# Reordered second-norm stage, with unsplit fp32 products for part of the first up-projection tile

A Trainium2 kernel in Tile, reviewed for correctness before it was run.

## The reference

~~~python
import jax, jax.numpy as jnp
from jax import lax
import numpy as np
D_MODEL = 2048
BATCH = 1
SEQ = 256
DEPTH = 1
NSA_HEADS = 8
NSA_GROUPS = 2
NSA_HPG = NSA_HEADS // NSA_GROUPS
NSA_HD = 128
CMP_LEN = 32
CMP_STRIDE = 16
CMP_HID = 256
SLC_LEN = 64
SLC_TOPK = 16
WINDOW = 512
Q_BLOCK = 128
ML_HEADS = 4
ML_DQK = 128
ML_DV = 256
ML_CHUNK = 64
ML_CONV = 4
D_FF = 5632
FFN_CONV = 3
ALPHA = (2 * DEPTH) ** 0.25
BETA = (8 * DEPTH) ** -0.25
LN_EPS = 1e-5
NEG_INF = -1e30
IN_SIZES = (NSA_HEADS * NSA_HD, 3 * 2 * NSA_GROUPS * NSA_HD, 3 * NSA_HEADS,
            2 * ML_HEADS * ML_DQK, ML_HEADS * ML_DV, 2 * ML_HEADS, ML_HEADS * ML_DV, 2 * D_MODEL)
IN_COLS = (NSA_HEADS * NSA_HD + 3 * 2 * NSA_GROUPS * NSA_HD + 3 * NSA_HEADS
           + 2 * ML_HEADS * ML_DQK + ML_HEADS * ML_DV + 2 * ML_HEADS + ML_HEADS * ML_DV + 2 * D_MODEL)
kernel_name = "nsa_mlstm_convffn_hybrid"
def layer_norm(x, gain=None, bias=None):
    xf = x.astype(jnp.float32)
    mu = jnp.mean(xf, axis=-1, keepdims=True)
    var = jnp.mean(jnp.square(xf - mu), axis=-1, keepdims=True)
    y = (xf - mu) * lax.rsqrt(var + LN_EPS)
    if gain is not None:
        y = y * gain.astype(jnp.float32) + bias.astype(jnp.float32)
    return y.astype(x.dtype)
def masked_softmax(s, mask):
    p = jax.nn.softmax(jnp.where(mask, s, NEG_INF), axis=-1)
    return jnp.where(mask, p, 0.0)
def causal_dwconv(x, w, b):
    k, ch = w.shape
    y = lax.conv_general_dilated(x, w[:, None, :].astype(x.dtype), window_strides=(1,),
                                 padding=[(k - 1, 0)], dimension_numbers=('NWC', 'WIO', 'NWC'),
                                 feature_group_count=ch)
    return y + b.astype(x.dtype)
def compress_blocks(k, pe, w1, w2):
    b, s, g, hd = k.shape
    n_ch = s // CMP_STRIDE
    r = CMP_LEN // CMP_STRIDE
    ch = k.reshape(b, n_ch, CMP_STRIDE, g, hd)
    blocks = jnp.concatenate([ch[:, j:n_ch - r + 1 + j] for j in range(r)], axis=2)
    blocks = blocks + pe[None, None, :, None, :].astype(k.dtype)
    flat = blocks.transpose(0, 1, 3, 2, 4).reshape(b, n_ch - r + 1, g, CMP_LEN * hd)
    return jax.nn.gelu(flat @ w1) @ w2
def nsa_attention(q, kv, gate_raw, cmp_pe, cmp_w1, cmp_w2):
    b, s, _ = q.shape
    q = q.reshape(b, s, NSA_GROUPS, NSA_HPG, NSA_HD)
    kv = kv.reshape(b, s, 3, 2, NSA_GROUPS, NSA_HD)
    gates = jax.nn.sigmoid(gate_raw).reshape(b, s, NSA_GROUPS, NSA_HPG, 3)
    scale = NSA_HD ** -0.5
    kc = compress_blocks(kv[:, :, 0, 0], cmp_pe[0], cmp_w1[0], cmp_w2[0])
    vc = compress_blocks(kv[:, :, 0, 1], cmp_pe[1], cmp_w1[1], cmp_w2[1])
    n_cmp = kc.shape[1]
    n_slc = s // SLC_LEN
    ks = kv[:, :, 1, 0].reshape(b, n_slc, SLC_LEN, NSA_GROUPS, NSA_HD).transpose(0, 3, 1, 2, 4)
    vs = kv[:, :, 1, 1].reshape(b, n_slc, SLC_LEN, NSA_GROUPS, NSA_HD).transpose(0, 3, 1, 2, 4)
    pad = ((0, 0), (WINDOW, 0), (0, 0), (0, 0))
    kw = jnp.pad(kv[:, :, 2, 0], pad)
    vw = jnp.pad(kv[:, :, 2, 1], pad)
    c_start = jnp.arange(n_cmp) * CMP_STRIDE
    s_start = jnp.arange(n_slc) * SLC_LEN
    overlap = ((c_start[:, None] < s_start[None, :] + SLC_LEN)
               & (c_start[:, None] + CMP_LEN > s_start[None, :])).astype(jnp.float32)
    n_sel = min(SLC_TOPK, n_slc)
    n_blk = s // Q_BLOCK
    q_blocks = q.reshape(b, n_blk, Q_BLOCK, NSA_GROUPS, NSA_HPG, NSA_HD).swapaxes(0, 1)
    g_blocks = gates.reshape(b, n_blk, Q_BLOCK, NSA_GROUPS, NSA_HPG, 3).swapaxes(0, 1)
    bidx = jnp.arange(b)[:, None, None, None]
    gidx = jnp.arange(NSA_GROUPS)[None, :, None, None]
    slc_ids = jnp.arange(n_slc)
    def block(args):
        blk, qb, gb = args
        t = blk * Q_BLOCK + jnp.arange(Q_BLOCK)
        s_c = jnp.einsum('bqghd,bngd->bghqn', qb, kc, preferred_element_type=jnp.float32) * scale
        mask_c = (c_start + CMP_LEN - 1)[None, :] <= t[:, None]
        p_c = masked_softmax(s_c, mask_c)
        o_c = jnp.einsum('bghqn,bngd->bqghd', p_c, vc)
        imp = jnp.sum(p_c, axis=2) @ overlap
        cur = t // SLC_LEN
        forced = (slc_ids[None, :] == 0) | (slc_ids[None, :] == cur[:, None]) | (slc_ids[None, :] == cur[:, None] - 1)
        valid = s_start[None, :] <= t[:, None]
        score = jnp.where(forced, 1e6, jnp.where(valid, imp, -1.0))
        idx = lax.top_k(score, n_sel)[1]
        k_sel = ks[bidx, gidx, idx]
        v_sel = vs[bidx, gidx, idx].reshape(b, NSA_GROUPS, Q_BLOCK, n_sel * SLC_LEN, NSA_HD)
        s_s = jnp.einsum('bqghd,bgqnld->bghqnl', qb, k_sel, preferred_element_type=jnp.float32) * scale
        s_s = s_s.reshape(b, NSA_GROUPS, NSA_HPG, Q_BLOCK, n_sel * SLC_LEN)
        pos = idx[..., None] * SLC_LEN + jnp.arange(SLC_LEN)
        mask_s = (pos <= t[None, None, :, None, None]).reshape(b, NSA_GROUPS, 1, Q_BLOCK, n_sel * SLC_LEN)
        p_s = masked_softmax(s_s, mask_s)
        o_s = jnp.einsum('bghqm,bgqmd->bqghd', p_s, v_sel)
        kwb = lax.dynamic_slice_in_dim(kw, blk * Q_BLOCK, WINDOW + Q_BLOCK, axis=1)
        vwb = lax.dynamic_slice_in_dim(vw, blk * Q_BLOCK, WINDOW + Q_BLOCK, axis=1)
        kpos = blk * Q_BLOCK - WINDOW + jnp.arange(WINDOW + Q_BLOCK)
        mask_w = (kpos[None, :] <= t[:, None]) & (kpos[None, :] > t[:, None] - WINDOW) & (kpos[None, :] >= 0)
        s_w = jnp.einsum('bqghd,bkgd->bghqk', qb, kwb, preferred_element_type=jnp.float32) * scale
        p_w = masked_softmax(s_w, mask_w)
        o_w = jnp.einsum('bghqk,bkgd->bqghd', p_w, vwb)
        gbf = gb.astype(jnp.float32)
        return gbf[..., 0:1] * o_c + gbf[..., 1:2] * o_s + gbf[..., 2:3] * o_w
    out = lax.map(block, (jnp.arange(n_blk), q_blocks, g_blocks))
    return out.swapaxes(0, 1).reshape(b, s, NSA_HEADS * NSA_HD).astype(q.dtype)
def mlstm(qk, v, if_raw, o_raw, conv_w, conv_b, gate_b, norm_g):
    b, s, _ = qk.shape
    qk = jax.nn.silu(causal_dwconv(qk, conv_w, conv_b))
    q, k = jnp.split(qk, 2, axis=-1)
    gi = (if_raw + gate_b).astype(jnp.float32)
    i_pre = gi[..., :ML_HEADS]
    log_f = jax.nn.log_sigmoid(gi[..., ML_HEADS:])
    nc = s // ML_CHUNK
    def chunks(a, d):
        return a.reshape(b, nc, ML_CHUNK, ML_HEADS, d).transpose(1, 0, 3, 2, 4).astype(jnp.float32)
    def gchunks(a):
        return a.reshape(b, nc, ML_CHUNK, ML_HEADS).transpose(1, 0, 3, 2)
    qc = chunks(q, ML_DQK)
    kc = chunks(k, ML_DQK) * (ML_DQK ** -0.5)
    vc = chunks(v, ML_DV)
    causal = jnp.tril(jnp.ones((ML_CHUNK, ML_CHUNK), dtype=bool))
    def body(carry, xs):
        c_st, n_st, m_st = carry
        qt, kt, vt, ig, lf = xs
        bcum = jnp.cumsum(lf, axis=-1)
        dmat = jnp.where(causal, bcum[..., :, None] - bcum[..., None, :] + ig[..., None, :], NEG_INF)
        inter = bcum + m_st[..., None]
        m_t = jnp.maximum(inter, jnp.max(dmat, axis=-1))
        w_inter = jnp.exp(inter - m_t)
        smat = jnp.einsum('bhtd,bhsd->bhts', qt, kt) * jnp.exp(dmat - m_t[..., None])
        num = w_inter[..., None] * jnp.einsum('bhtd,bhvd->bhtv', qt, c_st) + jnp.einsum('bhts,bhsv->bhtv', smat, vt)
        den = w_inter * jnp.einsum('bhtd,bhd->bht', qt, n_st) + jnp.sum(smat, axis=-1)
        h = num / jnp.maximum(jnp.abs(den), jnp.exp(-m_t))[..., None]
        b_last = bcum[..., -1]
        a = b_last[..., None] - bcum + ig
        m_new = jnp.maximum(b_last + m_st, jnp.max(a, axis=-1))
        decay = jnp.exp(b_last + m_st - m_new)
        wa = jnp.exp(a - m_new[..., None])
        c_new = decay[..., None, None] * c_st + jnp.einsum('bhs,bhsv,bhsd->bhvd', wa, vt, kt)
        n_new = decay[..., None] * n_st + jnp.einsum('bhs,bhsd->bhd', wa, kt)
        return (c_new, n_new, m_new), h
    init = (jnp.zeros((b, ML_HEADS, ML_DV, ML_DQK), jnp.float32),
            jnp.zeros((b, ML_HEADS, ML_DQK), jnp.float32),
            jnp.zeros((b, ML_HEADS), jnp.float32))
    _, h = lax.scan(body, init, (qc, kc, vc, gchunks(i_pre), gchunks(log_f)))
    h = h.transpose(1, 0, 3, 2, 4).reshape(b, s, ML_HEADS, ML_DV)
    mu = jnp.mean(h, axis=-1, keepdims=True)
    var = jnp.mean(jnp.square(h - mu), axis=-1, keepdims=True)
    h = ((h - mu) * lax.rsqrt(var + LN_EPS)).reshape(b, s, ML_HEADS * ML_DV) * norm_g.astype(jnp.float32)
    return (h * jax.nn.sigmoid(o_raw.astype(jnp.float32))).astype(qk.dtype)
def token_mixer(h, w_in, cmp_pe, cmp_w1, cmp_w2, ml_conv_w, ml_conv_b, ml_gate_b, ml_norm_g,
                w_br_nsa, w_br_ml, w_o):
    proj = h @ w_in
    offs = np.cumsum(IN_SIZES)[:-1].tolist()
    nsa_q, nsa_kv, nsa_g, ml_qk, ml_v, ml_if, ml_o, merge_g = jnp.split(proj, offs, axis=-1)
    y_nsa = nsa_attention(nsa_q, nsa_kv, nsa_g, cmp_pe, cmp_w1, cmp_w2)
    y_ml = mlstm(ml_qk, ml_v, ml_if, ml_o, ml_conv_w, ml_conv_b, ml_gate_b, ml_norm_g)
    g_nsa, g_ml = jnp.split(jax.nn.sigmoid(merge_g), 2, axis=-1)
    merged = g_nsa * (y_nsa @ w_br_nsa) + g_ml * (y_ml @ w_br_ml)
    return merged @ w_o
def conv_ffn(h, w_up, conv_w, conv_b, w_down):
    a, g = jnp.split(h @ w_up, 2, axis=-1)
    a = causal_dwconv(a, conv_w, conv_b)
    return (jax.nn.silu(a) * g) @ w_down
def setup_inputs(seed: int = 0) -> dict:
    key = jax.random.key(seed)
    ks = jax.random.split(key, 24)
    def nrm(k, shape, scale):
        return jax.random.normal(k, shape, jnp.float32) * scale
    d = D_MODEL
    ml_qk_w = 2 * ML_HEADS * ML_DQK
    f_bias = jnp.linspace(3.0, 6.0, ML_HEADS)[None, :] + nrm(ks[9], (DEPTH, ML_HEADS), 0.1)
    i_bias = nrm(ks[10], (DEPTH, ML_HEADS), 0.1)
    return {
        "x": nrm(ks[0], (BATCH, SEQ, d), 1.0),
        "c": nrm(ks[1], (BATCH, d), 1.0),
        "w_ada": nrm(ks[2], (DEPTH, d, 6 * d), d ** -0.5),
        "b_ada": nrm(ks[3], (DEPTH, 6 * d), 0.01),
        "w_in": nrm(ks[4], (DEPTH, d, IN_COLS), d ** -0.5),
        "cmp_pe": nrm(ks[5], (DEPTH, 2, CMP_LEN, NSA_HD), 0.02),
        "cmp_w1": nrm(ks[6], (DEPTH, 2, CMP_LEN * NSA_HD, CMP_HID), (CMP_LEN * NSA_HD) ** -0.5),
        "cmp_w2": nrm(ks[7], (DEPTH, 2, CMP_HID, NSA_HD), CMP_HID ** -0.5),
        "ml_conv_w": nrm(ks[8], (DEPTH, ML_CONV, ml_qk_w), ML_CONV ** -0.5),
        "ml_conv_b": nrm(ks[11], (DEPTH, ml_qk_w), 0.01),
        "ml_gate_b": jnp.concatenate([i_bias, f_bias], axis=-1),
        "ml_norm_g": 1.0 + nrm(ks[12], (DEPTH, ML_HEADS * ML_DV), 0.02),
        "w_br_nsa": nrm(ks[13], (DEPTH, NSA_HEADS * NSA_HD, d), (NSA_HEADS * NSA_HD) ** -0.5),
        "w_br_ml": nrm(ks[14], (DEPTH, ML_HEADS * ML_DV, d), (ML_HEADS * ML_DV) ** -0.5),
        "w_o": nrm(ks[15], (DEPTH, d, d), BETA * d ** -0.5),
        "w_up": nrm(ks[16], (DEPTH, d, 2 * D_FF), d ** -0.5),
        "ffn_conv_w": nrm(ks[17], (DEPTH, FFN_CONV, D_FF), FFN_CONV ** -0.5),
        "ffn_conv_b": nrm(ks[18], (DEPTH, D_FF), 0.01),
        "w_down": nrm(ks[19], (DEPTH, D_FF, d), BETA * D_FF ** -0.5),
        "ln_g": 1.0 + nrm(ks[20], (DEPTH, 2, d), 0.02),
        "ln_b": nrm(ks[21], (DEPTH, 2, d), 0.01),
    }
def reference(x, c, w_ada, b_ada, w_in, cmp_pe, cmp_w1, cmp_w2, ml_conv_w, ml_conv_b, ml_gate_b,
              ml_norm_g, w_br_nsa, w_br_ml, w_o, w_up, ffn_conv_w, ffn_conv_b, w_down, ln_g, ln_b):
    c_act = jax.nn.silu(c)
    for l in range(DEPTH):
        mod = (c_act @ w_ada[l] + b_ada[l])[:, None, :]
        sh1, sc1, g1, sh2, sc2, g2 = jnp.split(mod, 6, axis=-1)
        h = layer_norm(x) * (1.0 + sc1) + sh1
        y = token_mixer(h, w_in[l], cmp_pe[l], cmp_w1[l], cmp_w2[l], ml_conv_w[l], ml_conv_b[l],
                        ml_gate_b[l], ml_norm_g[l], w_br_nsa[l], w_br_ml[l], w_o[l])
        x = layer_norm(ALPHA * x + g1 * y, ln_g[l, 0], ln_b[l, 0])
        h = layer_norm(x) * (1.0 + sc2) + sh2
        y = conv_ffn(h, w_up[l], ffn_conv_w[l], ffn_conv_b[l], w_down[l])
        x = layer_norm(ALPHA * x + g2 * y, ln_g[l, 1], ln_b[l, 1])
    return x
_drawn_inputs = setup_inputs
def setup_inputs(seed=0):
    import zlib
    import numpy as np
    out = dict(_drawn_inputs(seed))
    spreads = {}
    factors = {'b_ada': 6.782,
     'cmp_pe': 198.59,
     'ml_conv_b': 23.334,
     'ml_norm_g': 92.963,
     'ffn_conv_b': 22.893,
     'ln_b': 3.865}
    for name, (base, spread) in spreads.items():
        noise = np.random.default_rng([zlib.crc32(name.encode()), seed]).standard_normal(out[name].shape)
        drawn = base * np.exp(spread * noise) if base else spread * noise
        out[name] = __import__('jax').numpy.asarray(drawn.astype(out[name].dtype))
    for name, factor in factors.items():
        out[name] = (out[name] * factor).astype(out[name].dtype)
    return out
~~~

## The kernel before

This version passed the check below.

Parts that the change does not touch are left out, as marked.

~~~python
from contextlib import ExitStack
import concourse.bass as bass
import concourse.tile as tile
from concourse import mybir
from concourse._compat import with_exitstack
F32 = mybir.dt.float32
F32R = mybir.dt.float32r
AF = mybir.ActivationFunctionType
ALU = mybir.AluOpType
AX = mybir.AxisListType
PSUM = bass.MemoryType.PSUM
P = 128
S = 256
D = 2048
KD = D // P
H, G, HPG, HD = 8, 2, 4, 128
NCMP = 15
CMP_LEN, CMP_STRIDE = 32, 16
MH, MDV = 4, 256
DFF = 5632
KF = DFF // P
ALPHA = 2 ** 0.25
EPS = 1e-5
NEG = -1e30
SCALE = HD ** -0.5
NBLK = 24
NDOWN = 4 * 11
NEV = 100
GROUPS = (3, 6, 7)
STEPS = (((0, 1), (2, 3), (4,), (5,)), ((0, 1), (2, 3), (4, 5), (6,)))
PACE = ((28, 0.51), (54, 0.3), (96, 0.55))
FIRST = 2
HELD = 4
GR1, GR2 = 1.0, 0.5
UR = 0.5
NT2 = 8
RATES = (1.0, 0.75, 0.55)
WB = (7, 4, 4)
NU0, NU1 = 4, 1
NREST = 46
NIDLE = 12, 6
OFFB, OFFA, OFFN = (16, 48), 48, 64
MORD = (0, 2, 1, 3)
PTV = 2
YA = 2
ACOLS = 2596
AW = 392
A_MO, A_G, A_IF, A_V, A_MV = 0, 1024, 1048, 1056, 1568
(R_CW, R_CB, R_PE, R_NG, C_U, C_CADD, C_C01, C_SEL, C_ONE, R_N) = (
    0, 32, 40, 104, 112, 240, 272, 304, 336, 344)
R_ID, R_C, R_BADA, R_HEAD = 0, 128, 144, 240
R_FB, R_FN = 3 * KF, 4 * KF
# ... lines 53 to 64 left out
def build(ctx: ExitStack, tc: tile.TileContext, d, out, dbg=None):
# ... lines 66 to 70 left out
    p0 = ctx.enter_context(tc.tile_pool(name="p0", bufs=1))
    wp = ctx.enter_context(tc.tile_pool(name="wp", bufs=1))
    psm = ctx.enter_context(tc.tile_pool(name="psm", bufs=4, space=PSUM))
    psa = ctx.enter_context(tc.tile_pool(name="psa", bufs=4, space=PSUM))
    head = p0.tile([P, R_HEAD], F32, name="head")
    prm = cst = p0.tile([P, R_N], F32, name="prm")
    nc.sync.dma_start(head, d["head"])
    epsc = p0.tile([P, 1], F32, name="epsc")
    nc.vector.memset(epsc, EPS)
    modc = p0.tile([P, 6, KD], F32, name="modc")
    parts = p0.tile([P, 2, KD, 2], F32, name="parts")
    st0 = p0.tile([P, 4, 6], F32, name="st_0", tag="st", bufs=2)
    xt = p0.tile([P, 2, D], F32, name="xt", tag="t16")
# ... lines 84 to 89 left out
    def t2(shape, name, dt=F32):
        return p0.tile(shape, dt, name=name, tag="t2", bufs=NT2)
    def bank(pool, name, dt=F32):
        return pool.tile([P, 512], dt, name=name, tag="b")
    def load(src, after=None):
        n = src.shape[-1]
        t = wp.tile([P, 1024], F32, name="w", tag="w", bufs=WB[0])
# ... lines 97 to 101 left out
    def behind(ins, other):
        tc.add_manual_dep(ins.ins, other.ins.name, mybir.DependencyInfo(
            mybir.DependencyClass.NoSync, mybir.DependencyReason.DATA), reason="order")
    def halves(off):
        return [wp.tile([P, 1024 + OFFN], F32R, name=nm, tag=nm, bufs=b)[:, off:off + 1024]
                for nm, b in (("wh", WB[1]), ("wl", WB[2]))]
    def load_split(src, off=0, t=None, after=None):
        n = src.shape[-1]
        if t is None:
            t = load(src)
        wh, wl = halves(off)
        hi = nc.scalar.copy(wh[:, :n], t[:, :n])
        while moved:
            behind(moved.pop(0)(), hi)
        lows.append(nc.vector.tensor_sub(wl[:, :n], t[:, :n], wh[:, :n]))
        if after:
            behind(lows[-1], after)
# ... lines 119 to 127 left out
    def mm_b(ps, wh, wl, i, xt, k, start, stop):
        a, b = wh[:, i * P:(i + 1) * P], wl[:, i * P:(i + 1) * P]
        mm(ps, a, xt[:, k, 0, :], start, False)
        mm(ps, a, xt[:, k, 1, :], False, False)
        mm(ps, b, xt[:, k, 0, :], False, stop)
    def mm_a(ps, xt, k, t, wh, wl, start, stop):
        xh, xl = xt[:, k, 0, t * P:(t + 1) * P], xt[:, k, 1, t * P:(t + 1) * P]
        mm(ps, xh, wh, start, False)
        mm(ps, xh, wl, False, False)
        mm(ps, xl, wh, False, stop)
    def rstd_steps(var, out_ap, n, nm, after=None):
        t = p0.tile([P, 3, 8], F32, name="rs_" + nm, tag="rs", bufs=4)
# ... lines 140 to 164 left out
    crow = p0.tile([P, D], F32, name="crow")
# ... lines 166 to 173 left out
    def ada_chunk(m, k):
        if ring and ring[0] is None:
            ring.pop(0)
        elif ring:
            t = ring.pop(0)
            if cyclic:
                ring.append(t)
            r = (m * KD + k) * 2
            wide.append(nc.sync.dma_start(t.rearrange("p (i n) -> p i n", i=2),
                                          d["w_ada"][r:r + 2].rearrange("i p n -> p i n")))
            def products():
                ins = nc.vector.scalar_tensor_tensor(t, t, 1.0, crow, op0=ALU.mult, op1=ALU.mult,
                                                     accum_out=parts[:, row(m), k, 0:1])
# ... lines 187 to 189 left out
                while xlows:
                    behind(xlows.pop(0)(), ins)
            yield products, True
            return
        for i in range(2):
            t = load(d["w_ada"][(m * KD + k) * 2 + i])
            def products(t=t, i=i):
                ins = nc.vector.scalar_tensor_tensor(
                    t, t, 1.0, crow[:, i * 1024:(i + 1) * 1024], op0=ALU.mult, op1=ALU.mult,
                    accum_out=parts[:, row(m), k, i:i + 1])
                if lows:
                    behind(ins, lows[-1])
            yield products, i == 1
    def ada_cols(m, n, k0, k1, then=None):
        one = ring and ring[0] is not None
        for k in range(k0, k1):
            for i in range(n):
                for products, whole in ada_chunk(m + i, k):
                    if (k, i, whole) != (k1 - 1, n - 1, True):
                        yield products
        def last():
            products()
            o, v = modc[:, m:m + n, k0:k1], parts[:, row(m):row(m) + n, k0:k1, :]
            if not one:
                nc.vector.tensor_add(o, v[:, :, :, 0], v[:, :, :, 1])
            summed.append(nc.vector.tensor_add(o, v[:, :, :, 0] if one else o, bada[:, m:m + n, k0:k1]))
            if then:
                then()
# ... lines 218 to 234 left out
    class Ticker:
        def __init__(self):
            self.q, self.credit, self.late = [], 0.0, []
        def add(self, g, front=False):
            self.q.insert(min(1, len(self.q)) if front else len(self.q), g)
        def flush(self):
            late, self.late = self.late, []
            for f in late:
                f()
        def tick(self, n):
            self.flush()
            self.credit = self.credit + n if self.q else 0.0
            while self.credit >= 1 and self.q:
                self.credit -= 1
                try:
                    f = next(self.q[0])
                    if f:
                        self.late.append(f)
                except StopIteration:
                    self.q.pop(0)
# ... lines 255 to 269 left out
    pg = gst.enter_context(tc.tile_pool(name="pg", bufs=1))
    def big(name, offset=0):
        t = p0.tile([P, 2 * KD * S + OFFN], F32R, name=name, tag="hT")[:, offset:offset + 2 * KD * S]
        return t.rearrange("p (k a b) -> p k a b", k=KD, a=2)
    hT = big("hT")
    nT = pg.tile([P, KD, S], F32, name="nT", tag="u16")
    def ln_stats(src, nm):
        st = p0.tile([P, 4, 6], F32, name="st_" + nm, tag="st", bufs=2)
# ... lines 278 to 282 left out
    def ln_start(st, nm):
        mv = p0.tile([P, 3], F32, name="mv_" + nm, tag="mv", bufs=4)
# ... lines 285 to 314 left out
    def modulate_in(k0, k1):
# ... lines 316 to 319 left out
        fresh[:] = [nc.scalar.copy(hT[:, k0:k1, 0, :], tmp), 2]
        xlows.append(lambda: nc.vector.tensor_sub(hT[:, k0:k1, 1, :], tmp, hT[:, k0:k1, 0, :]))
    def modulate_one(k, src):
        tmp = t2([P, S], "hm1")
# ... lines 324 to 327 left out
    def ada_mod(k0, k1):
        while k0 < k1:
            k = min(k0 + 2, k1)
            yield from ada_cols(0, 2, k0, k, lambda k0=k0, k=k: (modulate_in(k0, k), ready.append(k)))
            k0 = k
    adaA = pg.tile([P, 2, D], F32, name="adaA", tag="gates0")
    adas = [adaA[:, i, :] for i in range(2)]
    ast = ExitStack()
    pa = ast.enter_context(tc.tile_pool(name="pa", bufs=1))
    accQ = pa.tile([P, H, S], F32, name="accQ")
    accM = pa.tile([P, 8, S], F32, name="accM", tag="m8")
# ... lines 339 to 343 left out
    def one_mod(k, low=lambda f: f()):
        yield from ada_cols(0, 2, k, k + 1, lambda: (low(modulate_one(k, nT[:, k, :])), ready.append(k + 1)))
    first, second, third = ada_cols(0, 2, 0, 1), one_mod(1, later.append), one_mod(2, later.append)
    splits = [halves(OFFB[i % 2]) for i in range(4)]
    begun = [None] * 5
# ... lines 349 to 352 left out
    def low(n):
        lows.append(nc.vector.tensor_sub(splits[n][1], begun[n], splits[n][0]))
    def opened(n, k, b0, w, x, end=False):
        for i in range(8):
            b = b0 + i
# ... lines 358 to 360 left out
    with tc.manual_schedule(engines={mybir.EngineType.DVE, mybir.EngineType.Activation, mybir.EngineType.PE}):
# ... lines 362 to 367 left out
        todo = [next(first) for _ in range(2)]
        begun[0] = load(d["w_in_b"][0])
        sums = [next(second) for _ in range(2)]
        for n in range(1, 4):
            begun[n] = load(d["w_in_b"][n])
        sums += [next(third) for _ in range(2)]
        begun[4] = load(d["w_in_b"][4], wide[-1])
        steps = []
        for t in range(2):
            st = p0.tile([P, 4, 6], F32, name="st_x%d" % t, tag="st", bufs=2)
# ... lines 378 to 385 left out
            mv, g = ln_start(st, "x%d" % t)
            mvx.append(mv)
            steps.append(g)
        normalise(0, 3)
        high(0)
# ... lines 391 to 434 left out
        high(3)
        splits.append(halves(OFFB[0]))
        high(4)
        low(2)
# ... lines 439 to 447 left out
        low(4)
        lows.append(later[1]())
        opened(4, 2, 8, 1, 0)
        opened(4, 2, 8, 0, 1, True)
    identr = pa.tile([P, P], F32R, name="identr")
    maskr = pa.tile([P, P], F32R, name="maskr")
    nc.vector.tensor_copy(identr, ident)
    accC = pa.tile([P, 4, S], F32, name="accC", tag="c4")
    KT = pa.tile([P, G, 2, 2, P], F32, name="KT")
    MV1 = MDV + 1
    projA = pa.tile([P, 2, ACOLS], F32, name="projA")
# ... lines 459 to 471 left out
    kcT = pa.tile([P, 2, 32], F32, name="kcT")
    nc.gpsimd.memset(kcT, 0.0)
    vcm = pa.tile([48, 2, P], F32R, name="vcm")
    selr = pa.tile([36, 4], F32R, name="selr")
    def compress():
# ... lines 477 to 479 left out
        for kv in range(2):
            xe = pa.tile([P, 32, 2, 16], F32, name="xe", tag="xe")
# ... lines 482 to 490 left out
            for i in range(8):
                t = load(d["cmp_w1"][kv * 8 + i])
                for l in range(4):
                    mm(ps[32 * l:32 * l + 32, :256],
# ... lines 495 to 506 left out
            else:
                gt = pa.tile([P, 2, 32], F32, name="gT0")
                nc.scalar.activation(gt, ps[:, :64].rearrange("p (a b) -> p a b", a=2), AF.Gelu_apprx_tanh)
            gTs.append(gt)
        ps = bank(psa, "ps_kc")
        for ho in range(2):
# ... lines 513 to 531 left out
    adaB = p0.tile([P, 2, D], F32, name="adaB", tag="t16")
    ring += [t[:, i, :] for i in range(2) for t in (adaA, adaB)]
    cyclic.append(1)
    gsig = pa.tile([P, 2, 24], F32, name="gsig")
    gview = gsig.rearrange("p t (h b) -> p t h b", b=3)
    so = projA[:, :, A_MO:A_MO + 1024]
    gb = pa.tile([P, 8], F32, name="gb")
# ... lines 539 to 545 left out
    gif = pa.tile([P, 2, 8], F32, name="gif")
    sm = pa.tile([P, 8, 2, 4], F32, name="sm")
    lf, mn, fc, uc, mc, em, den, rr = [sm[:, i] for i in range(8)]
    sc8 = pa.tile([P, 3, 16], F32, name="sc8")
    cadd = cst[:, C_CADD:C_CADD + 32].rearrange("p (t n) -> p t n", t=2)
    c01 = cst[:, C_C01:C_C01 + 32].rearrange("p (t n) -> p t n", t=2)
    def gate_steps(Pk, nTr):
# ... lines 553 to 573 left out
        mm(ps[:, 0:4], upper, lf[:, 0, :], True, True)
        mm(ps[:, 4:8], ones, lf[:, 0, :], True, False)
        mm(ps[:, 4:8], upper, lf[:, 1, :], False, True)
        nc.vector.tensor_copy(fc, ps[:, :8].rearrange("p (a b) -> p a b", a=2))
        nc.vector.tensor_sub(uc, gif[:, :, 0:4], fc)
# ... lines 579 to 617 left out
    def stream(src, width, per, off=0):
        for i in range(src.shape[0]):
# ... lines 620 to 622 left out
            if n > 4:
                t = load(cut, wide[-1] if ring else None)
                wh, wl = load_split(cut, off[i % 2], t, lows[-1] if n < 7 else None)
            else:
                wh, wl = splits[n]
# ... lines 628 to 641 left out
    for gi, kn in enumerate(GROUPS):
        nxt = gi < len(GROUPS) - 1
        if nxt:
            for ks in STEPS[gi]:
# ... lines 646 to 662 left out
        for b, ks in order_b(gi):
# ... lines 664 to 669 left out
            for k in ks:
# ... lines 671 to 681 left out
                else:
                    mm(o, wh, hT[:, k0 + k, 0, :], opening, False)
                    mm(o, wl, hT[:, k0 + k, 0, :], False, False)
                    lag.append((o, wh, hT[:, k0 + k, 1, :], False, end))
            if b % 2 == 1 and ks[-1] == kn - 1 and not (whole and nxt):
                catch_up()
# ... lines 688 to 691 left out
                if gi == 0:
                    moved.append(lambda dst=dst, src=src: nc.scalar.copy(dst, src))
                elif whole:
                    nc.scalar.copy(dst, src)
                else:
                    nc.vector.tensor_add(dst, src, dst)
                if not nxt and b == 3:
                    ring.clear()
                    rate = GR1
                    comp.append(compress())
                    tk.add(ada_cols(3, 2, 0, KD))
                if not nxt and b == NBLK - 1:
                    conv()
        for c in range(6):
# ... lines 706 to 714 left out
            for t in range(2):
# ... lines 716 to 719 left out
                if gi == 0:
                    moved.append(lambda dst=dst, src=src: nc.scalar.copy(dst, src))
                else:
                    nc.vector.tensor_add(dst, src, dst)
            if not nxt:
                if c == 2:
                    while comp:
                        work()
                    Pk = pa.tile([P, 16, 48], F32R, name="Pk", tag="c4")
                    nTr = pa.tile([36, 384], F32R, name="nTr", tag="xe")
# ... lines 730 to 736 left out
    def rows_gen(w, i0, tiles, xT, nm):
        pss = [bank(psm, "ps_%s%d" % (nm, t)) for t in range(2)]
        for i in range(tiles):
            wh, wl = load_split(w[i0 + i])
            for j in range(2):
                k = 2 * i + j
# ... lines 743 to 752 left out
    gates0 = pg.tile([P, OFFN + 2 * NU0 * 512], F32, name="gates0", tag="gates0")[:, OFFN:]
# ... lines 754 to 770 left out
    y_nsaT = pg.tile([P, H, 2, S], F32R, name="y_nsaT", tag="u16")
    y_mlT = p0.tile([P, 8, 2, S], F32R, name="y_mlT", tag="t16")
# ... lines 773 to 779 left out
    def nsa_probs(g, t):
        Pt = []
        l8 = pa.tile([P, 4, 2], F32, name="l8", tag="l8", bufs=2)
        nm = pa.tile([P, 4, 2], F32, name="nm", tag="nm", bufs=2)
        mr = maskr[:, None, :]
        for b in range(2 if t == 0 else 4):
            ps = bank(psa, "ps_s")
            hs = (2 * b, 2 * b + 1) if t == 0 else (b,)
            for i, hh in enumerate(hs):
# ... lines 789 to 791 left out
                mm(ps[:, i * 256:i * 256 + n], q,
                   KT[:, g, 0:t + 1].rearrange("p t w k -> p (t w k)"), True, False)
                o = ps[:, i * 256 + n - 256:i * 256 + n]
                mm(o.rearrange("p (w k) -> p w k", w=2), identr, mr.to_broadcast([P, 2, P]), False, True)
            pt = t2([P, 2, 2, P], "pt")
            Pt.append(pt)
            src = ps.rearrange("p (a w k) -> p a w k", a=2, w=2)
            if t == 0:
# ... lines 800 to 835 left out
    def nsa_out(g, t, Pt):
# ... lines 837 to 839 left out
        for i, blk in enumerate(blocks):
# ... lines 841 to 854 left out
            v = vcm[:, g, :] if blk is None else projA[:, blk[0], A_V + (blk[1] * 2 + g) * P:
                                                       A_V + (blk[1] * 2 + g + 1) * P]
            late = lambda v=v, pT=pT, n=n, i=i: mm(psy, v, pT[:n], i == 0, i == len(blocks) - 1)
            yield
        late()
# ... lines 860 to 863 left out
    stm = pa.tile([P, MH, 2, 6], F32, name="stm")
    mvm = pa.tile([P, MH, 2, 2], F32, name="mvm")
    def ml_weights(h):
        ps = bank(psa, "ps_w")
        mm(ps[:, :384], selr[:, h:h + 1].to_broadcast([36, P]), nTr, True, False)
        mm(ps.rearrange("p (a b) -> p a b", a=2)[:, :, :P], maskr,
           identr[:, None, :].to_broadcast([P, 2, P]), False, True)
        W = t2([P, 384], "W%d" % h)
        nc.scalar.activation(W[:, :256], ps[:, :256], AF.Exp, bias=uc[:, 0, h:h + 1])
# ... lines 873 to 878 left out
    def ml_num(h, W):
        pn = [bank(psa, "ps_n") for _ in range(2)]
        mm(pn[0][:, :MV1], W[:, 0:P], mv1[:, 0, h], True, True)
        mm(pn[1][:, :MV1], W[:, P:2 * P], mv1[:, 0, h], True, False)
        mm(pn[1][:, :MV1], W[:, 2 * P:3 * P], mv1[:, 1, h], False, True)
        for t in range(2):
            nc.scalar.copy(num[:, h, t], pn[t][:, :MDV])
# ... lines 886 to 889 left out
    def ml_norm():
# ... lines 891 to 893 left out
        vr = pa.tile([P, 2, 4], F32, name="vr")
        rs = pa.tile([P, 2, 4], F32, name="rs2")
# ... lines 896 to 932 left out
    with tc.manual_schedule(engines={mybir.EngineType.PE}):
# ... lines 934 to 937 left out
        for h in range(MH):
            Ws.append(ml_weights(h))
            fill(1)
        probs(0, 0)
        fill(2)
        num = pa.tile([P, MH, 2, MDV], F32, name="num", tag="m8")
# ... lines 944 to 967 left out
    pm = mst.enter_context(tc.tile_pool(name="pm", bufs=1))
    g1 = pm.tile([P, D], F32, name="g1")
    for c in (1, 0):
        tk.add(ada_rows(2, g1, c), True)
    mgT = pm.tile([P, KD, 2, S], F32R, name="mgT")
    def turn_merged(c, tmps):
        for t in range(2):
            ps = bank(psa, "ps_mT")
            for i in range(4):
                nc.tensor.transpose(ps[:, i * P:(i + 1) * P], tmps[t][:, i * P:(i + 1) * P], ident)
            src = ps.rearrange("p (i s) -> p i s", i=4)
            hi, lo = [mgT[:, 4 * c:4 * c + 4, h, t * P:(t + 1) * P] for h in range(2)]
# ... lines 980 to 987 left out
    def gate_tiles():
        return [pm.tile([P, 512], F32, name="gt", tag="gt", bufs=6) for _ in range(2)]
# ... lines 990 to 992 left out
    for c in MORD:
        both = []
        for kind, yT in ((1, y_mlT), (0, y_nsaT)):
# ... lines 996 to 1007 left out
            if turn_late:
                turn_late()
                turn_late = None
            both.append(gt)
        for t in range(2):
            nc.vector.tensor_add(both[0][t], both[0][t], both[1][t])
        turn_late = lambda c=c, tmps=both[0]: turn_merged(c, tmps)
    dump("mgT", mgT.bitcast(F32))
    xz = p0.tile([P, 2, D], F32, name="xz", tag="t16")
    lnr = pg.tile([P, 2, D], F32, name="lnr", tag="u16")
# ... lines 1018 to 1039 left out
    def proj_rows(xT, kn, w, base, grow, first, st, hold, rate, nm, hooks=()):
        n = 0
        hooks = dict(hooks)
        for c in range(3 if hold else 4):
            pss = [bank(psm, "ps_%s%d" % (nm, t)) for t in range(2)]
            for i in range(kn // 2):
                wh, wl = load_split(w[base + n])
                n += 1
                for j in range(2):
# ... lines 1049 to 1060 left out
        for c in range(2):
            c0 = 1536 + 256 * c
            pss = [bank(psm, "ps_%s%d" % (nm, t)) for t in range(2)]
            for k0 in range(0, kn, 4):
                m = min(4, kn - k0)
                keep = hold(c, k0, m)
                if keep:
                    t_ = load(w[base + n])
                    wh, wl = keep
                    v = t_[:, :m * 256].rearrange("p (k n) -> p k n", k=m)
# ... lines 1071 to 1075 left out
                else:
                    wh, wl = load_split(w[base + n], OFFA)
                    wh, wl = (x[:, :m * 256].rearrange("p (k n) -> p k n", k=m) for x in (wh, wl))
                n += 1
# ... lines 1080 to 1082 left out
                            mm_a(ps[:, :256], xT, k, t, wh[:, j], wl[:, j], k == 0, k == kn - 1)
                            for j in range(m)]
                    if keep and t == 1:
                        later += part
                    else:
                        for f in part:
                            f()
            fin = residual_steps(pss[1], 1, c0, 256, grow, first, st)
            residual(pss[0], 0, c0, 256, grow, first, st)
            if keep:
                fins.append(fin)
            else:
                run_all(fin)
        for f in later:
            f()
        return fins
    def scaled(mv, t, c, lg):
        z = xz[:, t, c * 1024:(c + 1) * 1024]
        nc.vector.scalar_tensor_tensor(z, z, mv[:, 0:1], lg[:, c * 1024:(c + 1) * 1024],
                                       op0=ALU.subtract, op1=ALU.mult)
    def shifted(mv, t, c0, c1, lb, acc=None):
        z = xz[:, t, c0:c1]
        nc.vector.scalar_tensor_tensor(z, z, mv[:, 2:3], lb[:, c0:c1], op0=ALU.mult, op1=ALU.add,
                                       accum_out=acc)
    st = [p0.tile([P, 8, 6], F32, name="st1_%d" % t, tag="st1_%d" % t) for t in range(2)]
    hold1 = big("hold1", OFFA)
    hold0 = pg.tile([P, OFFN + KD * 256], F32R, name="hold0", tag="gates0")[:, OFFA:OFFA + KD * 256]
    hold0 = hold0.rearrange("p (k a n) -> p k a n", a=2, n=256)
    def hold_o(c, k, m):
        if c == 0 and k < 4:
            return None
        if c == 0 and k < KD // 2:
            g = [pm.tile([P, 512], F32R, name="gh", tag="gt", bufs=6).rearrange("p (a n) -> p a n", a=2)
                 for _ in range(m)]
            return Chunks(v[:, 0] for v in g), Chunks(v[:, 1] for v in g)
        h = hold1[:, k:k + m] if c else hold0[:, k - KD // 2:k - KD // 2 + m]
        return h[:, :, 0], h[:, :, 1]
    fin0, fin1 = proj_rows(mgT, KD, d["w_o"], 0, g1, True, st, hold_o, RATES[2], "o",
                     ((2, turn_late), (4, load_x), (12, lambda: load_ln(lnr, 0)), (22, tk.drain)))
    zi = pm.tile([P, 512], F32R, name="zi", tag="gt", bufs=6)
    nc.gpsimd.memset(zi.bitcast(F32), 0.0)
    psi = bank(psm, "ps_i")
    def wait(n):
        for _ in range(n):
            tc.keep_in_program_order(nc.tensor.matmul(psi, zi[:, :P], zi, start=True, stop=True))
    n2 = pg.tile([P, OFFN + 2 * D], F32, name="n2", tag="gates0")[:, OFFN:]
    n2 = n2.rearrange("p (t n) -> p t n", t=2)
    h2T = big("h2T")
    sqs = [p0.tile([P, 12], F32, name="sq%d" % t) for t in range(2)]
    nc.gpsimd.memset(sqs[1][:, 5:6], 0.0)
    mv2 = [p0.tile([P, 3], F32, name="mv_n%d" % t, tag="mv", bufs=4) for t in range(2)]
    def first_norm(t, c, mv, wide):
        sq = sqs[t]
        shifted(mv, t, c * 512, (c + wide) * 512, lnr[:, 1, :], sq[:, c:c + 1])
        if c == 0:
            nc.vector.tensor_scalar(sq[:, 8:9], sq[:, 0:1], -1.0 / (wide * 512), None, op0=ALU.mult)
    def squares(t, c, wide):
        sq, o = sqs[t], n2[:, t, c * 512:(c + wide) * 512]
        nc.scalar.activation(o, xz[:, t, c * 512:(c + wide) * 512], AF.Square,
                             bias=sq[:, 8:9], accum_out=sq[:, 4 + c:5 + c])
    def second_stats(t, parts):
        sq, m = sqs[t], mv2[t]
        m0, s1, s2, dm = [sq[:, 8 + i:9 + i] for i in range(4)]
        if len(parts) == 2:
            nc.vector.tensor_add(s1, *[sq[:, i:i + 1] for i in parts])
        else:
            nc.vector.tensor_reduce(s1, sq[:, 0:4], axis=AX.X, op=ALU.add)
        nc.vector.tensor_scalar(dm, s1, 1.0 / D, m0, op0=ALU.mult, op1=ALU.add)
        nc.vector.tensor_scalar(m[:, 0:1], s1, 1.0 / D, None, op0=ALU.mult)
        nc.vector.tensor_mul(dm, dm, dm)
        yield
        if len(parts) == 2:
            nc.vector.tensor_add(s2, *[sq[:, 4 + i:5 + i] for i in parts])
        else:
            nc.vector.tensor_reduce(s2, sq[:, 4:8], axis=AX.X, op=ALU.add)
        nc.vector.scalar_tensor_tensor(m[:, 1:2], s2, 1.0 / D, dm, op0=ALU.mult, op1=ALU.subtract)
        steps = rstd_steps(m[:, 1:2], m[:, 2:3], 1, "n%d" % t)
        yield from steps
        if t == 0:
            nmr(m)
        yield
    def second_norm(t, c0, c1):
        m = mv2[t]
        z, o = xz[:, t, c0:c1], n2[:, t, c0:c1]
        if t == 0:
            nc.scalar.activation(o, z, AF.Identity, bias=m[:, 1:2], scale=m[:, 2:3])
        else:
            nc.vector.tensor_scalar(o, z, m[:, 0:1], m[:, 2:3], op0=ALU.subtract, op1=ALU.mult)
    psn, psu, tmps, ews = {}, {}, {}, []
    acc = [bank(psm, "ps_u%d" % t) for t in range(2)]
    def early_split():
        ews.append(load_split(d["w_up"][len(ews)]))
    def turn2(q, t):
        psn[q, t] = bank(psa, "ps_n2")
        for i in range(4):
            k = 4 * q + i
            nc.tensor.transpose(psn[q, t][:, i * P:(i + 1) * P], n2[:, t, k * P:(k + 1) * P], ident)
    def modulated(q, t, engine):
        src = psn.pop((q, t))
        tmps[q, t] = t2([P, 4, P], "hm")
        for i in range(4):
            k = 4 * q + i
            x, o = src[:, i * P:(i + 1) * P], tmps[q, t][:, i, :]
            if engine is nc.vector:
                nc.vector.tensor_scalar(o, x, modc[:, 4, k:k + 1], modc[:, 3, k:k + 1], op0=ALU.mult, op1=ALU.add)
            else:
                nc.scalar.activation(o, x, AF.Identity, bias=modc[:, 3, k:k + 1], scale=modc[:, 4, k:k + 1])
    def part(q, t, a):
        return h2T[:, 4 * q:4 * q + 4, a, t * P:(t + 1) * P]
    def high_part(q, t):
        nc.scalar.copy(part(q, t, 0), tmps[q, t])
    def low_part(q, t):
        nc.vector.tensor_sub(part(q, t, 1), tmps.pop((q, t)), part(q, t, 0))
    def products(q, t, lo, ks=range(4)):
        for k in [4 * q + i for i in ks]:
            wh, wl = [w[:, k % 2 * 512:(k % 2 + 1) * 512] for w in ews[k // 2]]
            x = h2T[:, k, lo, t * P:(t + 1) * P]
            if lo:
                mm(acc[t], x, wh, False, k == KD - 1)
            else:
                mm(acc[t], x, wh, k == 0, False)
                mm(acc[t], x, wl, False, False)
    for _ in range(4):
        early_split()
    with tc.manual_schedule(engines={mybir.EngineType.DVE, mybir.EngineType.Activation, mybir.EngineType.PE}):
        mva, ra = ln_start(st[0], "z0")
        for c in range(2):
            scaled(mva, 0, c, lnr[:, 0, :])
            next(ra)
        next(ra)
        for c in range(2):
            first_norm(0, 2 * c, mva, 2)
            squares(0, 2 * c, 2)
        run_all(fin0)
        sa, sb = second_stats(0, (0, 2)), second_stats(1, range(4))
        next(sa)
        next(sa)
        next(fin1)
        for _ in sa:
            pass
        run_all(fin1)
        second_norm(0, 0, 512)
        wait(8)
        turn2(0, 0)
        second_norm(0, 512, 1024)
        turn2(1, 0)
        mvb, rb = ln_start(st[1], "z1")
        modulated(0, 0, nc.scalar)
        high_part(0, 0)
        wait(6)
        products(0, 0, 0)
        modulated(1, 0, nc.scalar)
        high_part(1, 0)
        products(1, 0, 0)
        for c in range(2):
            scaled(mvb, 1, c, lnr[:, 0, :])
            next(rb)
        next(rb)
        for c in range(4):
            first_norm(1, c, mvb, 1)
        for c, n in ((0, 2), (2, 1), (3, 1)):
            squares(1, c, n)
        next(sb)
        next(sb)
        second_norm(0, 1024, 1536)
        for _ in sb:
            pass
        dump("x1", xz)
        second_norm(1, 0, 512)
        second_norm(1, 512, 1024)
        wait(7)
        turn2(0, 1)
        turn2(1, 1)
        turn2(2, 0)
        low_part(0, 0)
        low_part(1, 0)
        modulated(0, 1, nc.scalar)
        high_part(0, 1)
        modulated(1, 1, nc.vector)
        high_part(1, 1)
        products(0, 0, 1)
        products(1, 0, 1)
        low_part(0, 1)
        low_part(1, 1)
        second_norm(1, 1024, 1536)
        products(0, 1, 0)
        turn2(2, 1)
        products(0, 1, 1)
        modulated(2, 0, nc.scalar)
        high_part(2, 0)
        modulated(2, 1, nc.vector)
        second_norm(1, 1536, 2048)
        products(1, 1, 0)
        products(1, 1, 1)
        early_split()
        early_split()
        high_part(2, 1)
        second_norm(0, 1536, 2048)
        for t in range(2):
            products(2, t, 0, (0, 1))
        turn2(3, 0)
        turn2(3, 1)
        low_part(2, 0)
        low_part(2, 1)
        modulated(3, 0, nc.scalar)
        modulated(3, 1, nc.vector)
        for t in range(2):
            products(2, t, 0, (2, 3))
        early_split()
        high_part(3, 0)
        early_split()
        high_part(3, 1)
        low_part(3, 0)
        low_part(3, 1)
        for t in range(2):
            products(2, t, 1)
        for i in (0, 2):
            for t in range(2):
                products(3, t, 0, (i, i + 1))
        for t in range(2):
            products(3, t, 1)
    dump("h2T", h2T.bitcast(F32))
    mst.close()
    gst.close()
    pf = ctx.enter_context(tc.tile_pool(name="pf", bufs=1))
    KH = KF // 2
    uTt = pf.tile([P, KH, 2, S], F32R, name="uTt")
    g2 = pf.tile([P, D], F32, name="g2")
    lnr2 = pf.tile([P, 2, D], F32, name="lnr2")
    padu = pf.tile([P, OFFA], F32, name="padu")
    hold2 = pf.tile([P, KH - KD, 2, 256], F32R, name="hold2")
    ffn = pf.tile([P, R_FN], F32, name="ffn")
    nc.sync.dma_start(ffn, d["ffn"])
    def up(j):
        if j < 2:
            ps = bank(psm, "ps_up")
            for t in range(2):
                for b in range(2):
                    c = (2 * b + j) * P
                    nc.tensor.transpose(ps[:, b * S + t * P:b * S + (t + 1) * P], ub[t][:, c:c + P], ident)
        else:
            ps = bank(psm, "ps_up")
            for b in range(2):
                for hf in range(2):
                    wh, wl = load_split(d["w_up"][j * 4 + b * 2 + hf], OFFB[hf])
                    for k in range(8):
                        mm_b(ps[:, b * S:(b + 1) * S], wh, wl, k, h2T, hf * 8 + k, hf == 0 and k == 0,
                             hf == 1 and k == 7)
                    tk.tick(UR)
        a, gate = ps[:, :S], ps[:, S:]
        fw = lambda i: ffn[:, 3 * j + i:3 * j + i + 1]
        av = t2([P, S], "av")
        nc.scalar.activation(av, a, AF.Identity, bias=ffn[:, R_FB + j:R_FB + j + 1], scale=fw(2))
        for i in (1, 0):
            sh = 2 - i
            nc.vector.scalar_tensor_tensor(av[:, sh:], a[:, :S - sh], fw(i), av[:, sh:],
                                           op0=ALU.mult, op1=ALU.add)
        nc.scalar.activation(av, av, AF.Silu)
        nc.vector.tensor_mul(av, av, gate)
        u = uTt[:, j % KH]
        nc.scalar.copy(u[:, 0, :], av)
        nc.vector.tensor_sub(u[:, 1, :], av, u[:, 0, :])
    ub = [t2([P, 512], "ub") for _ in range(2)]
    nc.scalar.copy(ub[0], acc[0])
    nc.vector.tensor_copy(ub[1], acc[1])
    for j in (2, 0, 1, *range(3, KH)):
        up(j)
        if j == 2:
            for c in range(2):
                tk.add(ada_rows(5, g2, c))
    tk.drain()
    load_ln(lnr2, 1)
    proj_rows(uTt, KH, d["w_down"], 0, g2, True, None, None, 0, "d")
    for j in range(KH, KF):
        up(j)
    st3 = [p0.tile([P, 8, 6], F32, name="st3_%d" % t, tag="st1_%d" % t) for t in range(2)]
    hold3 = big("hold3", OFFA)
    def hold(c, k, m):
        if c == 0:
            return None
        h = hold3[:, k:k + m] if k < KD else hold2[:, k - KD:k - KD + m]
        return h[:, :, 0], h[:, :, 1]
    for f in proj_rows(uTt, KH, d["w_down"], NDOWN, g2, False, st3, hold, 0, "d"):
        run_all(f)
    for t in range(2):
        mv = ln_aggr(st3[t], "o%d" % t)
        for c in range(2):
            scaled(mv, t, c, lnr2[:, 0, :])
        for c0, c1 in ((0, 1024), (1024, 1536), (1536, D)):
            shifted(mv, t, c0, c1, lnr2[:, 1, :])
            nc.sync.dma_start(out[t * P:(t + 1) * P, c0:c1], xz[:, t, c0:c1])
def _pack_rows(w):
    import numpy as np
    K = w.shape[0]
    r = [_pack_a(w[:, :1536], 512)]
    kp = -(-K // 512) * 512
    t = np.zeros((kp, 512), w.dtype)
    t[:K] = w[:, 1536:]
    t = t.reshape(kp // 512, 4, P, 2, 256).transpose(3, 0, 2, 1, 4)
    r.append(np.ascontiguousarray(t).reshape(-1, P, 1024))
    return np.concatenate(r)
def _pack_b(w, kn):
    K, N = w.shape
    a = w.reshape(K // (P * kn), kn, P, N // P, P)
    return a.transpose(3, 0, 2, 1, 4)
def _pack_u(w, cw, per):
    import numpy as np
    K, N = w.shape
    a = w.reshape(K // P, P, N // cw, cw).transpose(2, 0, 1, 3).reshape(-1, per, P, cw)
    return np.ascontiguousarray(a.transpose(0, 2, 1, 3)).reshape(-1, P, per * cw)
def _pack_a(w, cw):
    import numpy as np
    K, N = w.shape
    a = w.reshape(K // (2 * P), 2, P, N // cw, cw).transpose(3, 0, 2, 1, 4)
    return np.ascontiguousarray(a).reshape(N // cw * (K // (2 * P)), P, 2 * cw)
def pack(inputs):
# ... lines 1399 to 1441 left out
    for gi, kn in enumerate(GROUPS):
        rows = slice(k0 * P, (k0 + kn) * P)
        u = bc[rows].reshape(kn, P, NBLK, P)
        u = np.stack([u[k, :, b, :] for b, ks in order_b(gi) for k in ks]).reshape(-1, 8, P, P)
        tb.append(np.ascontiguousarray(u.transpose(0, 2, 1, 3)).reshape(-1, P, 1024))
        ta.append(_pack_u(ac[rows, :A_MV], AW, 2))
        tv.append(_pack_u(ac[rows, A_MV:], 512, 2))
        k0 += kn
    r["w_in_b"] = np.concatenate(tb)
# ... lines 1451 to 1456 left out
    r["w_o"] = _pack_rows(f["w_o"][0])
    up = f["w_up"][0]
    r["w_up"] = np.stack([_pack_b(up[:, :DFF], 8), _pack_b(up[:, DFF:], 8)], 1).reshape(KF * 4, P, 1024)
    r["w_up"][:8] = _pack_a(np.concatenate([up[:, c:c + 2 * P] for c in (0, DFF)], 1), 512)
    dn = f["w_down"][0]
    r["w_down"] = np.concatenate([_pack_a(dn[:DFF // 2], 512), _pack_rows(dn[DFF // 2:])])
# ... lines 1463 to 1466 left out
def kernel(**inputs):
# ... lines 1468 to 1471 left out
    from concourse.bass_utils import run_bass_kernel_spmd as _run
    nc = _bacc.Bacc("TRN2", target_bir_lowering=False, num_devices=1, dynamic_dma_scratch_size=1024)
    arrays, args = {}, {}
    for name, a in pack(inputs).items():
        arrays["in_%s_dram" % name] = a
        args[name] = nc.dram_tensor("in_%s_dram" % name, a.shape, _mybir.dt.from_np(a.dtype),
                                    kind="ExternalInput").ap()
    o = nc.dram_tensor("out_0_dram", (S, D), _mybir.dt.float32, kind="ExternalOutput").ap()
# ... lines 1480 to 1484 left out
~~~

## The change

The stage between the two norms and the first up-projection stalled TensorE while the first half of the tokens was split into high and low parts. The change loads the first six `w_up` chunks up front as plain fp32. It multiplies the modulated activations of token half 0, quarters 0 to 2, directly against those chunks with fp32 matmuls. Filler matmuls are dropped and the split of that half is deferred, since only later `up(j)` steps read it. The remaining norms, transposes and splits are reordered to feed TensorE sooner.

~~~diff
--- before.py
+++ after.py
@@ -1169,10 +1169,15 @@
         else:
             nc.vector.tensor_scalar(o, z, m[:, 0:1], m[:, 2:3], op0=ALU.subtract, op1=ALU.mult)
     psn, psu, tmps, ews = {}, {}, {}, []
     acc = [bank(psm, "ps_u%d" % t) for t in range(2)]
+    raws = [load(d["w_up"][i]) for i in range(6)]
     def early_split():
-        ews.append(load_split(d["w_up"][len(ews)]))
+        n = len(ews)
+        ews.append(load_split(d["w_up"][n], t=raws[n] if n < 6 else None))
+    def exact(q, t, i):
+        k = 4 * q + i
+        mm(acc[t], tmps[q, t][:, i, :], raws[k // 2][:, k % 2 * 512:(k % 2 + 1) * 512], k == 0, False)
     def turn2(q, t):
         psn[q, t] = bank(psa, "ps_n2")
         for i in range(4):
             k = 4 * q + i
@@ -1227,76 +1232,77 @@
         second_norm(0, 512, 1024)
         turn2(1, 0)
         mvb, rb = ln_start(st[1], "z1")
         modulated(0, 0, nc.scalar)
-        high_part(0, 0)
-        wait(6)
-        products(0, 0, 0)
+        for i in range(4):
+            exact(0, 0, i)
         modulated(1, 0, nc.scalar)
-        high_part(1, 0)
-        products(1, 0, 0)
+        second_norm(0, 1024, 1536)
         for c in range(2):
             scaled(mvb, 1, c, lnr[:, 0, :])
             next(rb)
         next(rb)
         for c in range(4):
             first_norm(1, c, mvb, 1)
+        exact(1, 0, 0)
+        exact(1, 0, 1)
+        turn2(2, 0)
+        exact(1, 0, 2)
+        exact(1, 0, 3)
         for c, n in ((0, 2), (2, 1), (3, 1)):
             squares(1, c, n)
         next(sb)
         next(sb)
-        second_norm(0, 1024, 1536)
+        modulated(2, 0, nc.scalar)
         for _ in sb:
             pass
         dump("x1", xz)
         second_norm(1, 0, 512)
         second_norm(1, 512, 1024)
-        wait(7)
+        exact(2, 0, 0)
         turn2(0, 1)
+        exact(2, 0, 1)
         turn2(1, 1)
-        turn2(2, 0)
-        low_part(0, 0)
-        low_part(1, 0)
+        exact(2, 0, 2)
+        exact(2, 0, 3)
+        high_part(0, 0)
         modulated(0, 1, nc.scalar)
         high_part(0, 1)
+        low_part(0, 0)
         modulated(1, 1, nc.vector)
         high_part(1, 1)
-        products(0, 0, 1)
-        products(1, 0, 1)
         low_part(0, 1)
         low_part(1, 1)
+        high_part(1, 0)
         second_norm(1, 1024, 1536)
+        second_norm(0, 1536, 2048)
         products(0, 1, 0)
         turn2(2, 1)
         products(0, 1, 1)
-        modulated(2, 0, nc.scalar)
-        high_part(2, 0)
+        low_part(1, 0)
         modulated(2, 1, nc.vector)
         second_norm(1, 1536, 2048)
+        early_split()
         products(1, 1, 0)
-        products(1, 1, 1)
-        early_split()
-        early_split()
-        high_part(2, 1)
-        second_norm(0, 1536, 2048)
-        for t in range(2):
-            products(2, t, 0, (0, 1))
         turn2(3, 0)
         turn2(3, 1)
-        low_part(2, 0)
+        products(1, 1, 1)
+        high_part(2, 1)
+        early_split()
         low_part(2, 1)
         modulated(3, 0, nc.scalar)
         modulated(3, 1, nc.vector)
-        for t in range(2):
-            products(2, t, 0, (2, 3))
+        products(2, 1, 0, (0, 1))
         early_split()
         high_part(3, 0)
+        high_part(3, 1)
         early_split()
-        high_part(3, 1)
+        products(2, 1, 0, (2, 3))
+        products(2, 1, 1)
+        high_part(2, 0)
         low_part(3, 0)
         low_part(3, 1)
-        for t in range(2):
-            products(2, t, 1)
+        low_part(2, 0)
         for i in (0, 2):
             for t in range(2):
                 products(3, t, 0, (i, i + 1))
         for t in range(2):
~~~

## The check

The check is the build for the chip, then a run in the instruction-level simulator with its race detector on. The run must end, and the outputs must be finite and agree with the reference within bounds. The ways it can end:

A. it passes
B. a data race: two accesses to the same memory (SBUF, PSUM or DRAM) that nothing orders, a PSUM bank conflict among them
C. a semaphore race: a wait that different increments can meet, or an increment or clear that is not ordered with a wait and can change what the wait sees
D. deadlock or hang: instructions wait on each other for ever, whether the build finds the cycle, the simulator stops, or the run times out
E. NaN or inf turns up in an output or on the way
F. wrong values: finite, but they differ from the reference by more than the check allows
G. a read of memory that was never written or still holds another tile's data, or an access out of bounds
H. the build refuses the kernel: no space, an operand or instruction that the hardware rules do not allow, or a check of the builder such as low-precision accumulation
I. the chip stops the program with an error

## The review, before the run

**Coverage of the accumulation.** `acc[0]` receives `exact(0,0,0..3)`, `exact(1,0,0..3)` and `exact(2,0,0..3)`, then `products(3, 0, ...)`. That is k = 0..15 once each. `acc[1]` receives `products` for q = 0..3, high and low. The group of `acc[0]` opens with `k == 0` in `exact(0,0,0)`. It closes in `products(3, t, 1)` at `k == KD - 1`. The interleaved `turn2` transposes go to `psa` banks, so no second start hits an `acc` bank.

**Operands of `exact`.** The stationary operand is `tmps[q, t][:, i, :]`, 128 channels by 128 tokens. The moving operand is `raws[k // 2][:, k % 2 * 512:...]`, the same indexing that `products` applies to the split halves. Both are F32, as in `compress`, where `mm` already takes a raw `load` result. The 512 fp32 output columns fill exactly one bank. Replacing the three-term split by an fp32 product should not lose accuracy.

**`w` slots (7).** `raws` holds six, and `w_up[6]` takes the seventh. `w_up[7]` needs one back. `raws[0]` is finished after `early_split` 0 and `exact(0,0,1)`, both earlier in the code. `raws[5]` is last read by `early_split` 5, before the load of chunk 6.

**`wh`/`wl` slots (4 each).** Splits 0 to 3 fill them.
- Split 4 needs `ews[0]`, whose readers are `products(0,1,0)` and `products(0,1,1)`, both above it.
- Split 5 needs `ews[1]`, with the same readers.
- Splits 6 and 7 need `ews[2]` and `ews[3]`, read by `products(1,1,0)` and `products(1,1,1)`, also above.
- Each split precedes its use: 4 before `products(2,1,0,(0,1))`, 5 before `(2,3)`, 6 and 7 before `products(3,...)`. There are eight splits in all.

**`t2` slots (8).** `modulated` runs eight times. Even if none were freed, eight slots suffice. `ub` comes after every `low_part`.

**PSUM.** The transposes and their readers run in the same order: 00, 10, 20, 01, 11, 21, 30, 31. The fifth transpose reuses the bank that `modulated(0,0)` has already read, and so on. In `psm`, `psi` now dies after `wait(8)`, which only relaxes pressure. Both `fin` generators have run before `exact(0,0,0)`.

**`tmps` lifetime.** `low_part` pops the tile. All `exact(q,0,*)` calls precede `low_part(q,0)`, including the late `low_part(2,0)`.

**`h2T`.** All eight `high_part` and all eight `low_part` calls remain, each high before its low. Deferred parts such as `high_part(2,0)` are written before `up(2)` reads the whole tile. `products(0,1,1)`, `products(1,1,1)` and `products(2,1,1)` each follow their `low_part`.

**`n2`.**
- `second_norm(0,1024,1536)` precedes `turn2(2,0)`.
- `second_norm(0,1536,2048)` precedes `turn2(3,0)`.
- `second_norm(1,...)` follows `squares(1,...)`, which uses the same bytes as scratch.
- The scale in `mv2[0]` is complete once `for _ in sa` has run.

**Deadlock.** The three manually ordered engines follow the code, and every data or slot wait points to earlier code. The blocking case is the ScalarE copy of split 4. It waits on `products(0,1,1)`, which waits on `low_part(0,1)`, already issued. Loads sit on another queue and wait only on earlier work.

**Races.** No manual semaphores are added. The new readers of `raws` and `tmps` are ordinary tile accesses, so their dependencies are tracked.

**Least trusted place.** One PSUM group in `acc[0]` now mixes F32 and F32R matmuls, and F32 runs at 512 columns. The shown code has each kind, and `nsa_probs` already has the mix in one group. PSUM accumulates fp32 in both cases, and the Trainium skill's page "TensorE: Matmul & The Clock Gate" gives 512 moving columns for all dtypes. The body of `mm` and the rest of `load` are not shown, which leaves a small remainder.

Chances: A 91%, B 1%, C 0.5%, D 3%, E 0.5%, F 1.5%, G 1%, H 1.3%, I 0.2%.
Forecast: A.

## The result

The version passed the check. It also gave the right result on a Trainium2 chip.

## An earlier try

An earlier version of this change read memory that it had not written, or went out of bounds:

~~~text
RuntimeError: Attempt to read data for sbuf tensor h2T_6450 (id: 926) accessed memory that's potentially conflicting with
  - hT_109 (line 272, id: 14)
  - hold1_5662 (line 272, id: 817)
~~~

From that version to this one:

~~~diff
--- before.py
+++ after.py
@@ -1258,50 +1258,56 @@
         dump("x1", xz)
         second_norm(1, 0, 512)
         second_norm(1, 512, 1024)
         exact(2, 0, 0)
         turn2(0, 1)
         exact(2, 0, 1)
         turn2(1, 1)
         exact(2, 0, 2)
         exact(2, 0, 3)
+        high_part(0, 0)
         modulated(0, 1, nc.scalar)
         high_part(0, 1)
+        low_part(0, 0)
         modulated(1, 1, nc.vector)
         high_part(1, 1)
         low_part(0, 1)
         low_part(1, 1)
+        high_part(1, 0)
         second_norm(1, 1024, 1536)
         second_norm(0, 1536, 2048)
         products(0, 1, 0)
         turn2(2, 1)
         products(0, 1, 1)
-        early_split()
+        low_part(1, 0)
         modulated(2, 1, nc.vector)
         second_norm(1, 1536, 2048)
+        early_split()
         products(1, 1, 0)
         turn2(3, 0)
         turn2(3, 1)
         products(1, 1, 1)
         high_part(2, 1)
         early_split()
         low_part(2, 1)
         modulated(3, 0, nc.scalar)
         modulated(3, 1, nc.vector)
         products(2, 1, 0, (0, 1))
         early_split()
         high_part(3, 0)
         high_part(3, 1)
         early_split()
         products(2, 1, 0, (2, 3))
         products(2, 1, 1)
+        high_part(2, 0)
         low_part(3, 0)
         low_part(3, 1)
+        low_part(2, 0)
         for i in (0, 2):
             for t in range(2):
                 products(3, t, 0, (i, i + 1))
         for t in range(2):
             products(3, t, 1)
     dump("h2T", h2T.bitcast(F32))
     mst.close()
     gst.close()
     pf = ctx.enter_context(tc.tile_pool(name="pf", bufs=1))
~~~

## Which parts matter

Each of these was run through the same check:

- the change without its part at lines 1231 to 1236 (from `high_part(0, 0)`) of the kernel before: gave wrong values ("output 0 (1, 256, 2048): relative error 5.508e-01 (under 2e-2 is asked for); farthest at (0, 42, 1173): 5.269072532653809 for -1.913464069366455")

## Why

The finished version passes. An earlier try and a run with one part left out show some of the details it depends on.

**Filling `h2T`.** The direct products for token half 0 read `tmps` and `raws`, so they do not need `h2T`. The later `up(j)` steps do. `for j in (2, 0, 1, *range(3, KH))` starts with `up(2)`, and its `mm_b` reads `xt[:, k, 0, :]` and `xt[:, k, 1, :]` over all 256 tokens.

The earlier try had no `high_part` or `low_part` for (0,0), (1,0) and (2,0). Half 0 of k = 0 to 11 was therefore never written. `h2T` shares the tag "hT" with `hT` and `hold1`, so those bytes still belonged to them. The tool named both: "accessed memory that's potentially conflicting with" `hT_109` and `hold1_5662`. It does not name the reading instruction. Apart from `dump("h2T", h2T.bitcast(F32))`, whose body is not shown, `up(2)` is the first such reader in the code shown.

The finished version adds the six calls back, each high part before its low part. The last, `low_part(2, 0)`, stands before the `products(3, ...)` loops and so before `up(2)`.

**Each contribution once.** `acc[0]` takes k = 0 to 11 from `exact` and k = 12 to 15 from `products(3, 0, ...)`. `exact(0, 0, 0)` opens the group with `k == 0`.

Keeping the old lines 1231 to 1236 gave a relative error of 5.508e-01. By the code, that hybrid differs in three ways that bear on the values:
- `products(1, 0, 0)` and the four `exact(1, 0, i)` both add quarter 1.
- Quarter 0 loses its low-part term, because `products(0, 0, 1)` is gone.
- `second_norm(0, 1024, 1536)` is missing. Its old place is deleted and its new place lies in the reverted lines. `turn2(2, 0)` then transposes what `squares(0, 2, 2)` left in `n2` as scratch.

The farthest point, token 42, lies in half 0, which fits. The run does not say how much each difference contributes.

**Accuracy and dtypes.** `exact` multiplies unsplit F32 operands, and `products` then adds F32R terms to the same bank. The pass and the right result on the chip close the doubt about this mix here.

**`tmps`.** `low_part` pops its tile, and every `exact(q, 0, i)` stands above `low_part(q, 0)`. With that order reversed, `exact` would find no entry and the build would stop. Not run.

**`wh`/`wl` slots.** There are four of each. Split 4 reuses the slots of `ews[0]`, whose last readers are `products(0, 1, 0)` and `products(0, 1, 1)`, both above it. Splits 5, 6 and 7 likewise stand below the last readers of `ews[1]`, `ews[2]` and `ews[3]`.

A slip would be to place split 4 above `high_part(0, 1)`. In code order the waiter, split 4's ScalarE copy, would come first, and the holders, `products(0, 1, 0)` and `products(0, 1, 1)`, later. The copy would wait for those products to release the slot. The products would wait for `high_part(0, 1)`, queued behind the copy on ScalarE. That is a deadlock. Not run.

**PSUM banks and `w` slots.** The fifth to eighth `turn2` calls reuse banks read by `modulated` calls above them. Six raw chunks and `w_up[6]` fill the seven `w` slots. The load of `w_up[7]` needs one back, and `raws[0]` was last read by `exact(0, 0, 1)`, well above.

The evidence does not settle whether the reordering is faster, since no timing is shown. It also does not show why the earlier try's first `early_split` was moved down.

## On a chip

The version gave the right result on a Trainium2 chip, so the mixed F32 and F32R accumulation group held there as well as in the simulator. The Trainium skill's page "PSUM — Partial Sum Buffer" says that `has_written` mistakes raise no error on the chip, so there it is the right values, not the mere end of the run, that speak for this group. Whether TensorE stalls less on a chip is not shown.

## The review in hindsight

The forecast was right. Two steps decided it, and the extra runs bear both out.

The first is "All eight `high_part` and all eight `low_part` calls remain, each high before its low", joined with "written before `up(2)` reads the whole tile". It counts all sixteen writes, among them the six that the earlier try lacked, and names a reader that would have met another tile's bytes.

The second is the coverage count, "That is k = 0..15 once each", with "`second_norm(0,1024,1536)` precedes `turn2(2,0)`". In the run with the old lines kept, both statements stop being true, and the values were wrong.

The review placed its least trust in the mix of F32 and F32R in one group. The code shown already has such a mix in `nsa_probs`, and the chip result closes the point. The failures shown lie elsewhere, in missing `h2T` writes and in terms counted twice or not normalised. The review covered both areas but did not rank them as the likeliest slips. Its slot and bank counts agree with the code. No real flaw is found in them.

## What to carry to other kernels

When a new path lets one consumer skip a buffer, list every other consumer of that buffer and check that all of it is still written before the first of them. The earlier try dropped six writes that only later steps needed, and the tool refused the read. When old products are replaced by new ones, count each contribution to the accumulator once. When a statement is moved, check that exactly one copy remains above its reader: the run that kept the old lines left finite but wrong numbers.
